# A change to a kernel

A Trainium2 kernel in raw Bass. Each change is traced through the code before it is run; then its result is given, and at the end why.

## The inputs

From the reference program:

~~~python
D_MODEL = 1024
BATCH = 1
SEQ = 256
DEPTH = 2
GRID_W = 64
CTX_LEN = 256
HEAD_DIM = 64
A_HEADS = (D_MODEL // HEAD_DIM) // 2
A_KV_HEADS = 2
A_WIDTH = A_HEADS * HEAD_DIM
B_HEADS = (D_MODEL // HEAD_DIM) // 2
B_WIDTH = B_HEADS * HEAD_DIM
DECAY_LORA = 64
ICLR_LORA = 64
GATE_LORA = 128
C_HEADS = D_MODEL // HEAD_DIM
C_KV_HEADS = 4
C_WIDTH = C_HEADS * HEAD_DIM
WINDOW = 128
Q_BLOCK = 128
D_FF = 2816
N_MOD = 9
ROPE_THETA = 10000.0
EPS = 1e-6
GN_EPS = 64e-5
NEG_BIG = -1e30
A_COLS = A_WIDTH + 2 * A_KV_HEADS * HEAD_DIM
A_SPLITS = (A_WIDTH, A_WIDTH + A_KV_HEADS * HEAD_DIM)
RWKV_COLS = 3 * B_WIDTH + 2 * DECAY_LORA + 2 * ICLR_LORA + GATE_LORA
RWKV_SPLITS = (B_WIDTH, 2 * B_WIDTH, 3 * B_WIDTH, 3 * B_WIDTH + 2 * DECAY_LORA,
               3 * B_WIDTH + 2 * DECAY_LORA + 2 * ICLR_LORA)
EVEN_COLS = A_COLS + RWKV_COLS
ODD_COLS = C_WIDTH + 2 * C_KV_HEADS * HEAD_DIM
ODD_SPLITS = (C_WIDTH, C_WIDTH + C_KV_HEADS * HEAD_DIM)
ATTN_QBLOCK = 128
def setup_inputs(seed=0):
    out = dict(first_inputs(seed))
    for name, value in second_inputs(seed + 1).items():
        if name != "x":
            out[name + "_2"] = value
    return out
def setup_inputs(seed=0):
    import zlib
    import numpy as np
    out = dict(_drawn_inputs(seed))
    spreads = {}
    factors = {'q_gain': 8.0,
     'k_gain': 8.0,
     'rwkv_w2': 4.206,
     'rwkv_k_k': 6.811,
     'rwkv_k_a': 4.948,
     'rwkv_gn_w': 8.0,
     'rwkv_gn_b': 8.0,
     'sink': 8.0,
     'l0_norm_2': 5.519,
     'l0_b_mod_2': 3.897,
     'l0_mla_q_norm_2': 8.0,
     'l0_mla_w_uq_2': 4.408,
     'l0_mla_kv_norm_2': 8.0,
     'l0_mlstm_conv_b_2': 64.0,
     'l0_mlstm_b_i_2': 63.922,
     'l0_mlstm_norm_2': 6.803,
     'l1_norm_2': 3.949,
     'l1_b_mod_2': 4.035,
     'l1_gla_norm_2': 8.0,
     'l1_na_rpb_2': 8.0}
    for name, (base, spread) in spreads.items():
        noise = np.random.default_rng([zlib.crc32(name.encode()), seed]).standard_normal(out[name].shape)
        drawn = base * np.exp(spread * noise) if base else spread * noise
        out[name] = __import__('jax').numpy.asarray(drawn.astype(out[name].dtype))
    for name, factor in factors.items():
        out[name] = (out[name] * factor).astype(out[name].dtype)
    return out
~~~

## The kernel

This version passes the check below. Parts that the changes do not touch are left out, as marked.

~~~python
from contextlib import ExitStack
import numpy as np
import concourse.bass as bass
from concourse import mybir
F32 = mybir.dt.float32
F32R = mybir.dt.float32r
I32 = mybir.dt.int32
ALU = mybir.AluOpType
ACT = mybir.ActivationFunctionType
AX = mybir.AxisListType
P = 128
D = 1024
KT = D // P
TC = 256
T = 2 * TC
TT = T // P
DFF = 2816
FT = DFF // P
GRID_W = 64
HD = 64
# ... lines 21 to 23 left out
RING = 4
# ... lines 25 to 29 left out
CTX, LAT, ALL = (0, TC), (TC, T), (0, T)
# ... lines 31 to 38 left out
TABLES = [("reset", T), ("ident64", HD), ("wmask", 2 * P), ("cosme", TC), ("sinme", TC), ("cosmo", TC), ("sinmo", TC), ("cosmk", TC),
# ... lines 40 to 64 left out
SLAB_AT, N_SLABS = offsets(SLABS)
MULTIPLIED = []
for stage, n in SLABS:
    MULTIPLIED += [(f"ffn_in{stage[-1]}", IN_SLABS), (f"ffn_out{stage[-1]}", OUT_SLABS)] if stage.startswith("ffn") else [(stage, n)]
DONE_AT, _ = offsets(MULTIPLIED)
SPLIT_AT, _ = offsets([(stage, n) for stage, (_, n) in DONE_AT.items()
                       if not stage.startswith(("mods", "mla_up"))])
FIRST_SPLITS = [stage for stage in SPLIT_AT if not stage.startswith("ffn_out")]
def gpsimd_splits(stage):
    return 0 if stage.startswith("ffn_out") else 2 if stage.endswith("_out") else 1
FIRST_AT, _ = offsets([(stage, gpsimd_splits(stage)) for stage in FIRST_SPLITS])
VECTOR_SPLIT_AT, _ = offsets([(stage, n - gpsimd_splits(stage)) for stage, (_, n) in SPLIT_AT.items()])
EARLY = -1
NORMS = [(ALL, 0, KT, 2, 0), (ALL, 3 * KT, 4 * KT, 2, 1), (ALL, 6 * KT, 7 * KT, 4, 2),
         (ALL, 72, 72 + KT, 2, 3), (ALL, 72 + 3 * KT, 72 + 4 * KT, 2, 4), (LAT, 72 + 6 * KT, 72 + 7 * KT, 4, 5),
         (ALL, 144, 144 + KT, 2, 7), (ALL, 168, 168 + KT, 4, 8)]
GAIN_NORMS = [("fgain", 0, 6), ("fn", 4, 9)]
# ... lines 82 to 93 stand in the diff
             ("l1_out", LAT, 168 + 2 * KT)]
# ... lines 95 to 101 stand in the diff
    if which == "odd":
        return [(t, qt) for t in range(8) for qt in (2, 3)]
    if which == "mla":
        return [(t, qt) for t in range(4) for qt in range(TT)]
    return [(t, qt) for t in range(4) for qt in (2, 3)]
def pairs_before(a):
    return sum(len(attention_pairs(which)) for which in ATTENTIONS[:a])
def build(nc, xin, ctx2, condrows, stream_k, stream_f, vecs, consts, tables, small, nabias, out):
    VO, NV = offsets(VECS)
    CO, NCST = offsets(CONSTS)
    TO, _ = offsets(TABLES)
    SO, NS = offsets(SMALL)
    with ExitStack() as ctx:
        def sb(name, shape):
            return ctx.enter_context(nc.sbuf_tensor(name, shape, F32))
        def sem(name):
            return ctx.enter_context(nc.semaphore(name))
        X = sb("residual_stream", [P, KT, T])
        with ExitStack() as shared:
            H_HI = shared.enter_context(nc.sbuf_tensor("input_hi", [P, KT, T], F32R))
            HID = shared.enter_context(nc.sbuf_tensor("hidden_hi_lo", [P, 44, T], F32R))
            shared.enter_context(nc.sbuf_tensor("hidden_work", [P, 6, T], F32))
            H_LO = shared.enter_context(nc.sbuf_tensor("input_lo", [P, KT, T], F32R))
            SPLIT = shared.enter_context(nc.sbuf_tensor("weights_hi_lo", [P, 2, 2, D], F32R))
        H = sb("mixer_io", [P, KT, T])
        BIG = sb("projections", [P, 30, T])
        WORK = sb("work", [P, 28, T])
# ... lines 129 to 140 left out
        banks = ctx.enter_context(nc.psum_tensor("bank", [P, 8, 512], F32))
        pb = [banks[:, i, :] for i in range(8)]
# ... lines 143 to 149 left out
        def C(name, i=0, n=None):
            o, w = CO[name]
            return cst[:, o + i:o + i + (w if n is None else n)]
        def TAB(name, i=0, n=None):
            first = {"cosme": "cosme", "sinme": "cosme", "cosmo": "cosme", "sinmo": "cosme", "cosmk": "cosme",
                     "sinmk": "cosme", "ident64": "reset"}.get(name, name)
            o, w = TO[name][0] - TO[first][0] + 3 * T, TO[name][1]
            return SPARE[:, :, :].rearrange("p a t -> p (a t)")[:, o + i:o + i + (w if n is None else n)]
# ... lines 158 to 160 left out
        def tiles(ap, n=P):
            return ap.rearrange("p (a n) -> p a n", n=n)
        def over(ap, n):
            return ap.unsqueeze(1).to_broadcast([ap.shape[0], n, ap.shape[1]])
        def tok(i):
            return slice(i * P, (i + 1) * P)
# ... lines 167 to 187 left out
        tables_loaded = sem("tables_loaded")
# ... lines 189 to 195 left out
        copied = [sem("tile_copied_by_scalar"), sem("tile_copied_by_vector")]
# ... lines 197 to 202 left out
        heads_ready = sem("heads_ready")
        values_ready = sem("values_by_token_ready")
# ... lines 205 to 209 left out
        turned_copied = sem("transposed_probs_copied")
        mixed = sem("values_mixed")
        mixed_copied = sem("mixed_values_copied")
        mixer_hi, mixer_split = sem("mixer_output_hi_ready"), sem("mixer_output_lo_ready")
        mixer_ready = sem("mixer_output_ready")
# ... lines 215 to 254 left out
        def split_product(pe, out, place, q, x_hi, x_lo, first, last):
            w, weights = slice(q * P, (q + 1) * P), split_place(place)
            pe.matmul(out, weights[:, 0, w], x_hi, start=first, stop=False)
            pe.matmul(out, weights[:, 0, w], x_lo, start=False, stop=False)
            return pe.matmul(out, weights[:, 1, w], x_hi, start=False, stop=last)
# ... lines 260 to 452 left out
        def gain_norm_scalar(act, g, x_ready, x0):
            _, bank, place = GAIN_NORMS[g]
            last_squares(act, LAT, x_ready, x0, None if g else "l0_in")
            root(act, LAT, bank, place)
        def gain_norm_tensor(pe, g):
            sum_squares(pe, LAT, *GAIN_NORMS[g][1:])
        def gain_norm_vector(dve, g):
            gain, bank, place = GAIN_NORMS[g]
            a, b = LAT
            if g == 0:
                first_splits_vector(dve, "l0_in")
            dve.wait_ge(rooted, place + 1)
# ... lines 465 to 480 stand in the diff
                pe.wait_ge(copied[who], linear_copies_before(p, who) - 1)
            first_products(pe, stage, norm, LINEAR_RUNS[p][0][1])
            run = 0
            for r, (steps, cols) in enumerate(LINEAR_RUNS[p]):
# ... lines 485 to 501 stand in the diff
                at = run
                while at < run + steps and at < 4:
                    step(at, None, cols)
                    if beside is not None and at:
                        next(beside, None)
                    at += 1
                turns = 0 if beside is not None else max(0, min(run + steps, n - 2) - at) // 4
# ... lines 509 to 520 left out
        def linear_out(at, i, a, b):
            return BIG[:, at, a:b] if i is None else BIG[:, bass.ds(i * 4 + at, 1), a:b].rearrange("p o t -> p (o t)")
        def linear_scalar(act, p, beside=None):
            stage, n, _ = LINEARS[p]
            n0, p0 = SLAB_AT[stage][0], DONE_AT[stage][0]
            def step(m, i, cols):
                a, b = cols
# ... lines 528 to 535 stand in the diff
            stage, n, _ = LINEARS[p]
            n0, p0, s0 = SLAB_AT[stage][0], DONE_AT[stage][0], SPLIT_AT[stage][0]
            def step(m, i, cols):
# ... lines 539 to 545 stand in the diff
                        dve.tensor_copy(out, pb[m % 4][:, a:b]).then_inc(copied[1], 1)
                    else:
                        dve.tensor_scalar(out, pb[m % 4][:, a:b], linear_scale(p, m), None, ALU.mult).then_inc(copied[1], 1)
            linear_steps(dve, p, step, beside)
        def all_copied(eng, p, who):
            eng.wait_ge(copied[who], linear_copies_before(p + 1, who))
        def add_tile(dve, cols, x, gate, bank, added):
            for s, p, q in segments(cols):
# ... lines 554 to 563 stand in the diff
                    pe.wait_ge(split_ready, i * 4 + (s0 + k - 1))
                    pe.wait_ge(mixer_added, i * 4 + (r * KT + k + 1))
                    for n, kt in enumerate(MIXER_ORDER[r]):
                        if k == 0:
                            pe.wait_ge(mixer_split, r * KT + n + 1)
                        mm = split_product(pe, pb[k][:, a:b], k, kt, OUT_HI[:, kt, a:b], OUT_LO[:, kt, a:b], n == 0,
                                           n == KT - 1)
                    mm.then_inc(slab_done, 1)
        def residual_scalar(act, r):
# ... lines 573 to 583 stand in the diff
                if m >= 3:
                    square_tile(act, (a, b), m - 3, mixer_added, x0)
        def residual_vector(dve, r):
# ... lines 587 to 595 stand in the diff
                    split_lo(dve, m, n0 + m + 2, s0 + m + 3)
# ... lines 597 to 599 left out
        def ffn_loop(eng, f, turn):
            n0, p0, turns = SLAB_AT[f"ffn{f}"][0], DONE_AT[f"ffn_in{f}"][0], FT // 2 - 1
# ... lines 602 to 645 left out
        def ffn_scalar(act, f):
# ... lines 647 to 649 left out
            def turn(i, n, p, t, each, first, last):
                for k in range(4):
# ... lines 652 to 657 left out
                    if k % 2:
                        act.wait_ge(hidden, counted(i, 2 + f * FT + t + j + 1, 2))
                        act.activation(hidden_tile(t + j, i, a, b), HIDDEN[:, j, a:b], ACT.Copy).then_inc(hidden_hi, 1)
# ... lines 661 to 674 left out
        def ffn_vector(dve, f):
# ... lines 676 to 678 left out
            def turn(i, n, p, t, each, first, last):
                for k in range(4):
# ... lines 681 to 690 left out
                    if k % 2:
                        dve.wait_ge(hidden_hi, counted(i, f * FT + t + j + 1, 2))
                        dve.tensor_tensor(hidden_tile(FT + t + j, i, a, b), HIDDEN[:, j, a:b],
                                          hidden_tile(t + j, i, a, b).bitcast(F32), ALU.subtract).then_inc(hidden_split, 1)
# ... lines 695 to 722 left out
        def attention_operands(which, t, b, qt):
# ... lines 724 to 727 left out
            if which == "odd":
                return BIG[rows, t, q], BIG[rows, 8 + t // 4, :], t // 4 * P + HD * b
            if which == "mla":
                return WORK[:, 2 * t + b, q], (EXTRA if b else WORK[:, 8:12, :])[:, t, :], t * P + HD * b
            return BIG[rows, 8 + t, q], BIG[rows, 12 + t, :], t * P + HD * b
# ... lines 733 to 746 stand in the diff
            n = len(pairs)
            pe.wait_ge(heads_ready, a + 1)
            pe.wait_ge(values_ready, a + 1)
            if which == "mla":
                pe.wait_ge(rope_spread, 8)
            for it in range(n + 3):
                if it < n:
                    t, qt = pairs[it]
                    nk = len(key_tiles(which, qt)) * P
                    if it >= 2:
                        pe.wait_ge(probs_ready, u0 + it - 1)
                    for b in range(2):
                        q, k, _ = attention_operands(which, t, b, qt)
                        mm = pe.matmul(pb[2 * (it % 2) + b][:, 0:nk], q, k[:, 0:nk], start=True, stop=True)
                    mm.then_inc(scores_ready, 1)
                u = it - 2
                if 0 <= u < n:
                    pe.wait_ge(probs_scaled, u0 + u + 1)
                    if u >= 1:
# ... lines 766 to 786 stand in the diff
            n = len(pairs)
            if which == "odd":
                dve.wait_ge(tables_loaded, 16 * 2)
            if which == "na":
                dve.wait_ge(nab_loaded, 16)
            for it in range(n + 4):
                if it < n:
                    t, qt = pairs[it]
                    nk = len(key_tiles(which, qt)) * P
                    sc, st = banks[:, 2 * (it % 2):2 * (it % 2) + 2, :], stat[:, it % 2, :, :]
# ... lines 797 to 803 stand in the diff
                        dve.tensor_tensor(sc[:, :, TC:T], sc[:, :, TC:T], bias, ALU.add)
                        dve.drain()
                    ins = dve.tensor_reduce(st[:, 0, :], sc[:, :, 0:nk], AX.X, ALU.max, negate=True)
                    if which == "odd":
# ... lines 808 to 817 left out
                if 0 <= u < n:
                    nk = len(key_tiles(which, pairs[u][1])) * P
                    st = stat[:, u % 2, :, :]
                    dve.wait_ge(probs_ready, u0 + u + 1)
                    if which == "odd":
                        dve.tensor_tensor(st[:, 4, :], st[:, 4, :], st[:, 3, :], ALU.add)
                        dve.drain()
                        if pairs[u][1] == 3:
                            dve.scalar_tensor_tensor(out=st[:, 4, :], in0=st[:, 2, :], scalar=C("padkeys"), in1=st[:, 4, :],
                                                     op0=ALU.mult, op1=ALU.add)
                            dve.drain()
# ... lines 829 to 850 stand in the diff
                    st = stat[:, it % 2, :, :]
                    act.wait_ge(max_ready, u0 + it + 1)
                    if it >= 2:
                        act.wait_ge(probs_turned, u0 + it - 1)
                    if which == "odd":
# ... lines 856 to 862 stand in the diff
                if 0 <= u < n:
                    nk = len(key_tiles(which, pairs[u][1])) * P
# ... lines 865 to 871 stand in the diff
        q_turned, q_rotated, k_turned = sem("query_half_ready"), sem("queries_rotated"), sem("key_half_ready")
# ... lines 873 to 876 left out
        def rotate(dve, jobs, scale, scratch, turned, late=False):
            for i, (x, bank, cos, sin) in enumerate(jobs):
                tmp = scratch[:, i, :]
                dve.scalar_tensor_tensor(out=tmp[:, 0:TC], in0=x[:, TC:T], scalar=scale, in1=cos, op0=ALU.mult,
                                         op1=ALU.mult)
                dve.wait_ge(turned, i + 1)
                dve.scalar_tensor_tensor(out=tmp[:, TC:T], in0=bank[:, TC:T], scalar=scale, in1=sin, op0=ALU.mult,
                                         op1=ALU.mult)
            dve.drain()
            for i, (x, _, _, _) in enumerate(jobs):
                if late:
                    dve.tensor_tensor(x[:, TC:TC + P], scratch[:, i, P:TC], scratch[:, i, TC + P:T], ALU.add)
                else:
                    dve.tensor_tensor(x[:, TC:T], scratch[:, i, 0:TC], scratch[:, i, TC:T], ALU.add)
        def turn_values(pe, src, n, bank0):
            for tt in range(TT):
                for j in range(n):
                    mm = pe.transpose(pb[bank0 + tt][:, j * P:(j + 1) * P], src[:, j, tt * P:(tt + 1) * P], C("ident"))
            return mm
        def even_heads_scalar(act):
# ... lines 897 to 905 left out
            for i in range(5):
                act.activation(pb[i][:, :], WORK[:, 20 + i, :], ACT.Exp, scale=-0.5).then_inc(qk_rooted, 1)
            act.wait_ge(values_turned, 1)
            act.activation(BIG[:, 28, :], pb[5][:, :], ACT.Copy).then_inc(values_ready, 1)
            for n in range(2):
                wkv_decays_scalar(act, n)
        def even_heads_tensor(pe):
# ... lines 913 to 915 left out
            for i in range(5):
                pe.wait_ge(qk_squared, i + 1)
                pe.matmul(pb[i][:, :], C("blk"), WORK[:, 20 + i, :], start=True, stop=True).then_inc(qk_summed, 1)
            for tt in range(TT):
                mm = pe.transpose(pb[5][:, tt * P:(tt + 1) * P], BIG[:, EVEN_Q + 5, tt * P:(tt + 1) * P], C("ident"))
            mm.then_inc(values_turned, 1)
            for i in range(5):
                pe.wait_ge(qk_normed, i + 1)
                pe.matmul(pb[i][:, TC:T], C("rot"), BIG[:, EVEN_Q + i, TC:T], start=True, stop=True).then_inc(qk_turned, 1)
        def even_heads_vector(dve):
            dve.wait_ge(tables_loaded, 16)
# ... lines 927 to 933 left out
            dve.drain()
# ... lines 935 to 961 stand in the diff
            all_copied(act, 2, 1)
# ... lines 963 to 965 left out
            for i, n in enumerate((3, 2)):
# ... lines 967 to 969 left out
                act.activation(pb[6 + i][:, :], WORK[:, 5 + i, :], ACT.Exp, scale=-0.5).then_inc(qk_rooted, 1)
# ... lines 971 to 973 left out
            for h in range(8):
                act.wait_ge(slab_done, UPD + h // 2 + 1)
                act.activation(WORK[:, h, :], pb[h][:, :], ACT.Copy, scale=96 ** -0.5).then_inc(q_copied, 1)
            act.wait_ge(slab_done, UPD + 5)
            for t in range(4):
                act.activation(WORK[0:HD, 8 + t, :], pb[t][0:HD, :], ACT.Copy)
                act.activation(EXTRA[HD:P, t, :], pb[t][HD:P, :], ACT.Copy).then_inc(k_copied, 1)
            act.wait_ge(values_turned, 3)
            for tt in range(TT):
                ins = act.activation(WORK[:, 12 + tt, :], pb[4 + tt][:, :], ACT.Copy)
            ins.then_inc(values_ready, 1)
            act.wait_ge(heads_ready, 3)
            for t in range(4):
                act.activation(WORK[HD:P, 8 + t, :], BIG[HD:P, 29, :], ACT.Copy).then_inc(rope_spread, 1)
        def mla_heads_tensor(pe):
# ... lines 989 to 991 left out
            pe.matmul(pb[5][0:ROWS, :], C("sel_f"), BIG[:, 29, :], start=True, stop=True).then_inc(gates_summed, 1)
# ... lines 993 to 1020 left out
            for h in range(8):
                pe.wait_ge(*((k_copied, h + 1) if h < 4 else (v_copied, h - 3)))
                pe.matmul(pb[h][:, TC:T], C("rotm"), WORK[:, h, TC:T], start=True, stop=True).then_inc(mq_turned, 1)
            pe.wait_ge(mq_rotated, 1)
            pe.matmul(pb[0][:, TC:T], C("rotm"), BIG[:, 29, TC:T], start=True, stop=True).then_inc(mk_turned, 1)
# ... lines 1026 to 1082 left out
        FACTORS = [[WORK[:, 12 + i, :] for i in range(3)], [SPARE[:, i, :] for i in range(3)]]
# ... lines 1084 to 1185 left out
        HALF = [slice(HD * i, HD * i + HD) for i in range(2)]
# ... lines 1187 to 1208 left out
        def wkv_scan_tensor(pe, d):
            for s, c in enumerate(chunk_order(d)):
                if s:
                    st = STATE[(s - 1) % 2]
                    pe.wait_ge(state_ready, NCH * d + s)
                    pairs = [(j, rows, slice(j * HD, (j + 1) * HD)) for j in range(4) for rows in HALF]
# ... lines 1215 to 1230 left out
        def wkv_start_tensor(pe, g):
# ... lines 1232 to 1239 left out
            def within(n):
                al, be, _ = FACTORS[n % 2]
# ... lines 1242 to 1248 left out
            def mixes(n, b):
                al, _, ka = FACTORS[n % 2]
# ... lines 1251 to 1290 left out
        def wkv_levels_tensor(pe, g):
            def square(bank, x, y):
                for i in range(2 * TT):
                    for half in HALF:
                        o = slice(i * HD, (i + 1) * HD)
                        mm = pe.matmul(pb[bank][half, o], x[half, o], y[half, o], start=True, stop=True)
                return mm
# ... lines 1298 to 1316 left out
        def wkv_ends_tensor(pe, g):
# ... lines 1318 to 1332 left out
            for u in range(2):
# ... lines 1334 to 1339 left out
                for tt in range(TT):
                    o = slice(4 * HD + tt * HD, 4 * HD + (tt + 1) * HD)
                    for half, hb in CORNERS:
                        ch = slice(n % 4 * P + hb * HD, n % 4 * P + hb * HD + HD)
# ... lines 1344 to 1698 left out
                ins = dve.tensor_copy(SELROW[:, 4 * d:4 * d + 4, :], along(C("ident", 32 * d, 4)[0:ROWS, :], P))
# ... lines 1700 to 1987 left out
        def gla_tensor(pe):
            pe.wait_ge(mixed_copied, pairs_before(4))
            def pairs(g):
# ... lines 1991 to 2019 left out
            def mix(g):
                early, late = (2, 3) if g < 2 else (3, 2)
# ... lines 2022 to 2044 left out
        def gla_scalar(act):
            def far(g):
# ... lines 2047 to 2050 left out
                act.activation(CTXA2[g % 2], banks[:, 4:6, :], ACT.Copy).then_inc(far_ready, 1)
# ... lines 2052 to 2057 left out
        def gla_vector(dve):
# ... lines 2059 to 2073 left out
            def add_output(g):
# ... lines 2075 to 2077 left out
                if g < 2:
                    dve.tensor_copy(y, tiles(pb[6][:, :], TC)).then_inc(gla_added, 1)
                else:
                    dve.tensor_tensor(y, y, tiles(pb[6][:, :], TC), ALU.add).then_inc(gla_added, 1)
# ... lines 2082 to 2099 left out
        def _(pe):
# ... lines 2101 to 2103 left out
            ffn_tensor(pe, 0)
            pe.wait_ge(consts_loaded, 16 * 2)
# ... lines 2106 to 2112 stand in the diff
            norm_tensor(pe, 2)
            ffn_tensor(pe, 1)
# ... lines 2115 to 2123 stand in the diff
            gain_norm_tensor(pe, 0)
# ... lines 2125 to 2138 stand in the diff
            gain_norm_tensor(pe, 1)
        @block.vector
        def _(dve):
# ... lines 2142 to 2144 left out
            ffn_vector(dve, 0)
            dve.wait_ge(consts_loaded, 16 * 2)
# ... lines 2147 to 2153 stand in the diff
            norm_vector(dve, 2, "ffn_in1")
            ffn_vector(dve, 1)
# ... lines 2156 to 2164 stand in the diff
            gain_norm_vector(dve, 0)
# ... lines 2166 to 2179 stand in the diff
            gain_norm_vector(dve, 1)
        @block.scalar
        def _(act):
            setup_scalar(act)
            inputs_scalar(act)
            norm_scalar(act, 0, "ffn_in0")
            ffn_scalar(act, 0)
# ... lines 2187 to 2193 stand in the diff
            norm_scalar(act, 2, "ffn_in1", mixer_added, 4 + 1)
            ffn_scalar(act, 1)
# ... lines 2196 to 2204 stand in the diff
            gain_norm_scalar(act, 0, ffn_added, 4 + 3 * KT + 1)
            act.wait_ge(ctx2_loaded, 16)
# ... lines 2207 to 2220 stand in the diff
            gain_norm_scalar(act, 1, mixer_added, 4 + 3 * KT + 1)
        def load_table(pool, first, last, stage):
            a, b = TO[first][0], sum(TO[last])
            pool.wait_ge(slab_done, sum(DONE_AT[stage]))
            pool.dma_start(SPARE[:, :, :].rearrange("p a t -> p (a t)")[:, 3 * T:3 * T + b - a], tables[:, a:b])\
                .then_inc(tables_loaded, 16)
        @block.gpsimd
        def _(pool):
# ... lines 2229 to 2243 left out
            pool.wait_ge(mixer_ready, KT)
# ... lines 2245 to 2251 left out
            pool.wait_ge(mod_read, MOD_BATCHES[4][1] - FIRST_MODS)
            pool.dma_start(EXTRA[:, :, :], condrows[:, 1, :]).then_inc(cond_loaded, 16)
# ... lines 2254 to 2260 stand in the diff
            add_squares_gpsimd(pool, NORMS[5][0], NORMS[5][4])
            first_splits_gpsimd(pool, "ffn_in3")
            norm_gpsimd(pool, 5)
            add_squares_gpsimd(pool, LAT, GAIN_NORMS[0][2])
# ... lines 2265 to 2277 left out
        def _(sp):
# ... lines 2279 to 2299 left out
            def load(n, src, i=None):
                if n >= RING:
                    left, count, step = last_read(n - RING)
                    sp.wait_ge(left, count if i is None else i * step + count)
                sp.dma_start(ring[:, n % RING, 0:src.shape[-1]], src).then_inc(slot_full[n % RING], 16)
            row = 0
            for stage, count in SLABS:
# ... lines 2307 to 2313 left out
                turns = (looped - first) // RING
# ... lines 2315 to 2334 left out
def shape_constants():
    p, f = np.arange(P)[:, None], np.arange(P)[None, :]
    c = {"ident": p == f, "blk": p // HD == f // HD, "ident64": p % 64 == np.arange(64)[None, :]}
    rot = np.zeros((P, P))
# ... lines 2339 to 2378 left out
def lay_out(a):
    heads = lambda order: np.concatenate([np.arange(h * HD, h * HD + HD) for h in order])
    even = heads([h for t in range(4) for h in (t, 4 + t)])
    odd = heads([h for q in range(2) for j in range(4) for h in (8 * q + j, 8 * q + 4 + j)])
# ... lines 2383 to 2386 left out
    def square(w):
        slabs_k.append(tiled(w))
# ... lines 2389 to 2409 left out
    square(np.concatenate([w[:, 768:], w[:, even], w[:, 512:768]], 1))
    w = a["even_w_out"][0]
    square(np.concatenate([w[even], w[512:]], 0))
# ... lines 2413 to 2419 stand in the diff
    c = np.arange(a["l0_w_in_2"].shape[1])
    krope, gates = c[640:672], c[2720:2736]
    square(padded(a["l0_w_in_2"], np.concatenate([c[0:640], c[672:2720], c[2736:3760], krope, gates, none(16), krope,
# ... lines 2423 to 2459 left out
    consts, tables = shape_constants()
    tok = lambda x: x[0].T.reshape(KT, P, TC).transpose(1, 0, 2)
# ... lines 2462 to 2487 left out
~~~

## The check

Each version is built for the chip and then run in the instruction-level simulator with its race detector on. The run must end, and the outputs must be finite and agree with the reference within bounds. A version can fail by a data race, a semaphore race, a deadlock, NaN or inf, wrong values, a read of memory that it has not written, or a refusal by the build. The simulator fills memory that was never written with NaN and refuses most reads of bytes that still belong to an earlier tile.

## Change 1, to the kernel above

~~~diff
--- before.py
+++ after.py
@@ -82,12 +82,16 @@
 FFN_BATCHES = (1, 3, 5)
 FFNS = [(ALL, 2 * KT), (ALL, 8 * KT), (ALL, 72 + 2 * KT), (LAT, 72 + 8 * KT)]
 LINEARS = [("even_in", 21, 1), ("odd_in", 12, 4), ("l0_in", 30, 6), ("l1_in", 29, 7)]
-LINEAR_RUNS = [[(13, ALL), (3, ALL), (3, ALL), (2, ALL)], [(8, LAT), (4, ALL)], [(30, ALL)], [(1, ALL), (4, ALL), (4, ALL), (4, LAT), (8, ALL), (8, LAT)]]
+LINEAR_RUNS = [[(13, ALL), (3, ALL), (3, ALL), (2, ALL)], [(4, ALL), (8, LAT)], [(30, ALL)], [(1, ALL), (4, ALL), (4, ALL), (4, LAT), (8, ALL), (8, LAT)]]
 QUERY_PLACES = (0, 1, 8, 9, 10, 11)
 def linear_place(p, m):
     if p == 0:
         return 7 + m
-    return ((m + 28) % 29) if p == 3 else m
+    return (m + 8) % 12 if p == 1 else (m + 28) % 29 if p == 3 else m
+def linear_bank(p, m):
+    return 7 if p == 1 and m >= 4 else m % 4
+def linear_copier(p, m):
+    return 0 if p == 1 and m >= 4 else m % 2
 def linear_scale(p, m):
     return HD ** -0.5 if p == 3 and linear_place(p, m) in QUERY_PLACES else 1.0
 RESIDUALS = [("even_out", ALL, 5 * KT), ("odd_out", LAT, 72 + 5 * KT), ("l0_out", ALL, 144 + 2 * KT),
@@ -95,7 +99,7 @@
 ATTENTIONS = ("even", "odd", "mla", "na")
 MIXER_ORDER = [tuple(range(KT)), tuple(range(KT)), tuple(range(KT)), (4, 5, 6, 7, 0, 1, 2, 3)]
 def linear_copies_before(p, who):
-    return 2 + sum((n + 1 - who) // 2 for _, n, _ in LINEARS[:p])
+    return 2 + sum(linear_copier(q, m) == who for q, (_, n, _) in enumerate(LINEARS[:p]) for m in range(n))
 def attention_pairs(which):
     if which == "even":
         return [(t, qt) for t in range(4) for qt in range(TT)]
@@ -465,16 +469,22 @@
             for kt in range(KT):
                 dve.scalar_tensor_tensor(out=X[:, kt, a:b], in0=X[:, kt, a:b], scalar=V(gain, kt),
                                          in1=pb[bank + 1][:, a:b], op0=ALU.mult, op1=ALU.mult).then_inc(scaled, 1)
-        def linear_tensor(pe, p, between=None):
+        def linear_copied(p, m):
+            who = linear_copier(p, m)
+            return copied[who], linear_copies_before(p, who) + sum(linear_copier(p, k) == who for k in range(m + 1))
+        def linear_tensor(pe, p, between=None, beside=None):
             stage, n, norm = LINEARS[p]
             def product(m, i, cols):
                 a, b = cols
                 c = VECTOR_SPLIT_AT[stage][0] + m
                 pe.wait_ge(split_ready, c if i is None else i * 4 + c)
-                c = linear_copies_before(p, m % 2) - 2 + m // 2 + 1
-                pe.wait_ge(copied[m % 2], c if i is None else i * 2 + c)
+                if linear_bank(p, m) == 7:
+                    pe.wait_ge(q_rotated, m - 4)
+                else:
+                    c = linear_copies_before(p, m % 2) - 2 + m // 2 + 1
+                    pe.wait_ge(copied[m % 2], c if i is None else i * 2 + c)
                 for kt in range(KT):
-                    mm = split_product(pe, pb[m % 4][:, a:b], EARLY if m == 2 else m, kt, H_HI[:, kt, a:b], H_LO[:, kt, a:b],
+                    mm = split_product(pe, pb[linear_bank(p, m)][:, a:b], EARLY if m == 2 else m, kt, H_HI[:, kt, a:b], H_LO[:, kt, a:b],
                                        kt == 0, kt == KT - 1)
                 mm.then_inc(slab_done, 1)
             for who in range(2):
@@ -485,17 +495,24 @@
                 m = max(run, 2)
                 while m < run + steps and m < 4:
                     product(m, None, cols)
+                    if beside is not None:
+                        next(beside, None)
                     m += 1
-                turns = max(0, run + steps - m) // 4
+                turns = 0 if beside is not None else max(0, run + steps - m) // 4
                 if turns:
                     with pe.Fori(0, turns) as i:
                         for k in range(4):
                             product(m + k, i, cols)
                 for k in range(m + 4 * turns, run + steps):
                     product(k, None, cols)
+                    if beside is not None:
+                        next(beside, None)
                 run += steps
                 if between is not None:
                     between(r)
+            if beside is not None:
+                for _ in beside:
+                    pass
         def linear_steps(eng, p, step, beside=None):
             n, run = LINEARS[p][1], 0
             for steps, cols in LINEAR_RUNS[p]:
@@ -528,8 +545,8 @@
                 act.wait_ge(slab_done, p0 + m + 1 if i is None else i * 4 + (p0 + m + 1))
                 if i is not None or 0 < m < n - 2:
                     split_hi(act, m, n0 + m + 2, D, i, 4)
-                if m % 2 == 0:
-                    act.activation(linear_out(linear_place(p, m), i, a, b), pb[m % 4][:, a:b], ACT.Copy,
+                if linear_copier(p, m) == 0:
+                    act.activation(linear_out(linear_place(p, m), i, a, b), pb[linear_bank(p, m)][:, a:b], ACT.Copy,
                                    scale=linear_scale(p, m)).then_inc(copied[0], 1)
             linear_steps(act, p, step, beside)
         def linear_vector(dve, p, beside=None):
@@ -539,7 +556,7 @@
                 a, b = cols
                 if i is not None or 0 < m < n - 2:
                     split_lo(dve, m, n0 + m + 2, s0 + m + 3 if i is None else i * 4 + (s0 + m + 3))
-                if m % 2:
+                if linear_copier(p, m):
                     dve.wait_ge(slab_done, p0 + m + 1 if i is None else i * 4 + (p0 + m + 1))
                     out = linear_out(linear_place(p, m), i, a, b)
                     if linear_scale(p, m) == 1.0:
@@ -554,10 +571,12 @@
                 ins = dve.scalar_tensor_tensor(out=x[:, p:q], in0=bank[:, p:q], scalar=gate[:, s:s + 1], in1=x[:, p:q],
                                                op0=ALU.mult, op1=ALU.add)
             ins.then_inc(added, 1)
-        OUT_HI, OUT_LO = HID[:, 0:KT, :], HID[:, KT:2 * KT, :]
+        def mixer_output(r):
+            return (BIG if r == 1 else H), *(HID[:, a:a + KT, :] for a in ((28, 36) if r == 1 else (0, KT)))
         def residual_tensor(pe, r):
             stage, (a, b), _ = RESIDUALS[r]
             s0 = VECTOR_SPLIT_AT[stage][0]
+            _, OUT_HI, OUT_LO = mixer_output(r)
             pe.wait_ge(first_ready, FIRST_AT[stage][0] + 2)
             with pe.Fori(0, KT // 4) as i:
                 for k in range(4):
@@ -573,11 +592,12 @@
             stage, (a, b), _ = RESIDUALS[r]
             n0, p0 = SLAB_AT[stage][0], DONE_AT[stage][0]
             x0 = 4 + r * KT + 1
+            OUT, OUT_HI, _ = mixer_output(r)
             for k in range(2):
                 first_split_scalar(act, stage, k)
             for n, kt in enumerate(MIXER_ORDER[r]):
                 act.wait_ge(mixer_ready, r * KT + n + 1)
-                act.activation(OUT_HI[:, kt, a:b], H[:, kt, a:b], ACT.Copy).then_inc(mixer_hi, 1)
+                act.activation(OUT_HI[:, kt, a:b], OUT[:, kt, a:b], ACT.Copy).then_inc(mixer_hi, 1)
             for m in range(2, KT):
                 act.wait_ge(slab_done, p0 + m - 1)
                 split_hi(act, m, n0 + m)
@@ -587,9 +607,10 @@
             stage, cols, gate = RESIDUALS[r]
             a, b = cols
             n0, p0, s0 = SLAB_AT[stage][0], DONE_AT[stage][0], SPLIT_AT[stage][0]
+            OUT, OUT_HI, OUT_LO = mixer_output(r)
             for n, kt in enumerate(MIXER_ORDER[r]):
                 dve.wait_ge(mixer_hi, r * KT + n + 1)
-                dve.tensor_tensor(OUT_LO[:, kt, a:b], H[:, kt, a:b], OUT_HI[:, kt, a:b].bitcast(F32), ALU.subtract)\
+                dve.tensor_tensor(OUT_LO[:, kt, a:b], OUT[:, kt, a:b], OUT_HI[:, kt, a:b].bitcast(F32), ALU.subtract)\
                    .then_inc(mixer_split, 1)
             for m in range(KT):
                 if m + 2 < KT:
@@ -733,14 +754,21 @@
         def attention_values(which, tile, ch):
             if which == "even":
                 return BIG[:, 28, tile * P + ch:tile * P + ch + HD]
+            if which == "odd":
+                return BIG[:, 20 + tile, ch:ch + HD]
             return WORK[:, 12 + tile, ch:ch + HD]
         def key_tiles(which, qt):
             if which == "odd":
                 return (0, 1, 3)
             return (0, 1) if qt < 2 else (0, 1, 2, 3)
         EVEN_Q = 22
-        PROBS = [WORK[:, 24 + 2 * i:26 + 2 * i, :] for i in range(2)]
-        TURNED = [WORK[:, 20 + 2 * i:22 + 2 * i, :] for i in range(2)]
+        ODD_MASK = BIG[:, 24, 0:TC]
+        def attention_probs(which, u):
+            return BIG[:, 12 + u % 2 * 2:14 + u % 2 * 2, :] if which == "odd" else WORK[:, 24 + u % 2 * 2:26 + u % 2 * 2, :]
+        def attention_turned(which, u):
+            return BIG[:, 16 + u % 2 * 2:18 + u % 2 * 2, :] if which == "odd" else WORK[:, 20 + u % 2 * 2:22 + u % 2 * 2, :]
+        def mix_bank(which, u):
+            return pb[6] if which == "odd" else pb[6 + u % 2]
         def attend_tensor(pe, a):
             which, u0 = ATTENTIONS[a], pairs_before(a)
             pairs = attention_pairs(which)
@@ -766,21 +794,24 @@
                         pe.wait_ge(turned_copied, u0 + u)
                     for b in range(2):
                         for i in range(len(key_tiles(which, pairs[u][1]))):
-                            mm = pe.transpose(pb[4 + b][:, tok(i)], PROBS[u % 2][:, b, tok(i)], C("ident"))
+                            mm = pe.transpose(pb[4 + b][:, tok(i)], attention_probs(which, u)[:, b, tok(i)], C("ident"))
                     mm.then_inc(probs_turned, 1)
                 u = it - 3
                 if 0 <= u < n:
                     t, qt = pairs[u]
                     keys = key_tiles(which, qt)
                     pe.wait_ge(turned_copied, u0 + u + 1)
-                    if u >= 2:
+                    if which == "odd" and u >= 1:
+                        pe.wait_ge(mixed_copied, u0 + u)
+                    elif u >= 2:
                         pe.wait_ge(mixed_copied, u0 + u - 1)
                     for i, tile in enumerate(keys):
                         for b in range(2):
                             ch = attention_operands(which, t, b, qt)[2]
-                            mm = pe.matmul(pb[6 + u % 2][HD * b:HD * b + HD, 0:P], attention_values(which, tile, ch),
-                                           TURNED[u % 2][:, b, tok(i)], start=i == 0, stop=i == len(keys) - 1)
+                            mm = pe.matmul(mix_bank(which, u)[HD * b:HD * b + HD, 0:P], attention_values(which, tile, ch),
+                                           attention_turned(which, u)[:, b, tok(i)], start=i == 0, stop=i == len(keys) - 1)
                     mm.then_inc(mixed, 1)
+                yield
         def attend_vector(dve, a):
             which, u0 = ATTENTIONS[a], pairs_before(a)
             pairs = attention_pairs(which)
@@ -797,7 +828,7 @@
                     sink = vec[:, VO["sink"][0] + 8 * (t // 4) + t % 4:][:, 0:5:4]
                     dve.wait_ge(scores_ready, u0 + it + 1)
                     if which == "odd":
-                        dve.tensor_tensor(sc[:, :, TC:nk], sc[:, :, TC:nk], over(TAB("wmask", (qt - 2) * P, P), 2), ALU.add)
+                        dve.tensor_tensor(sc[:, :, TC:nk], sc[:, :, TC:nk], over(ODD_MASK[:, (qt - 2) * P:(qt - 1) * P], 2), ALU.add)
                         dve.drain()
                     if which == "na":
                         bias = WORK[:, 0:8, :].rearrange("p a (b k) -> p (a b) k", k=TC)[:, 2 * it:2 * it + 2, :]
@@ -829,22 +860,26 @@
                     dve.reciprocal(st[:, 1, :], st[:, 4, :])
                     dve.drain()
                     for b in range(2):
-                        probs = PROBS[u % 2][:, b, 0:nk]
+                        probs = attention_probs(which, u)[:, b, 0:nk]
                         ins = dve.tensor_scalar(probs, probs, st[:, 1, b:b + 1], None, ALU.mult)
                     ins.then_inc(probs_scaled, 1)
                 u = it - 4
-                if 0 <= u < n:
+                if 0 <= u < n and which != "odd":
                     t, qt = pairs[u]
                     dve.wait_ge(mixed, u0 + u + 1)
                     dve.tensor_copy(H[:, t + (4 if which == "na" else 0), qt * P:qt * P + P], pb[6 + u % 2][:, 0:P])\
                        .then_inc(mixed_copied, 1)
-            if which == "odd":
-                dve.drain().then_inc(mixer_ready, KT)
+                yield
         def attend_scalar(act, a):
             which, u0 = ATTENTIONS[a], pairs_before(a)
             pairs = attention_pairs(which)
             n = len(pairs)
-            for it in range(n + 2):
+            for it in range(n + 4):
+                u = it - 4
+                if 0 <= u < n and which == "odd":
+                    t, qt = pairs[u]
+                    act.wait_ge(mixed, u0 + u + 1)
+                    act.activation(BIG[:, t, qt * P:qt * P + P], pb[6][:, 0:P], ACT.Copy).then_inc(mixed_copied, 1)
                 if it < n:
                     t, qt = pairs[it]
                     nk = len(key_tiles(which, qt)) * P
@@ -856,7 +891,7 @@
                         first = 0 if qt == 3 else 1
                         act.activation(st[:, 2 + first:4, :], st[:, first:2, :], ACT.Exp)
                     for b in range(2):
-                        ins = act.activation(PROBS[it % 2][:, b, 0:nk], pb[2 * (it % 2) + b][:, 0:nk], ACT.Exp,
+                        ins = act.activation(attention_probs(which, it)[:, b, 0:nk], pb[2 * (it % 2) + b][:, 0:nk], ACT.Exp,
                                              bias=st[:, 0, b:b + 1], accum_out=st[:, 4, b:b + 1])
                     ins.then_inc(probs_ready, 1)
                 u = it - 2
@@ -865,7 +900,8 @@
                     act.wait_ge(probs_turned, u0 + u + 1)
                     if u >= 2:
                         act.wait_ge(mixed, u0 + u - 1)
-                    act.activation(TURNED[u % 2][:, :, 0:nk], banks[:, 4:6, 0:nk], ACT.Copy).then_inc(turned_copied, 1)
+                    act.activation(attention_turned(which, u)[:, :, 0:nk], banks[:, 4:6, 0:nk], ACT.Copy).then_inc(turned_copied, 1)
+                yield
         qk_squared, qk_summed, qk_rooted = sem("head_or_rank_squared"), sem("head_or_rank_squares_summed"), sem("head_or_rank_rms_ready")
         qk_normed, qk_turned = sem("head_or_rank_normed"), sem("head_rotated_half_ready")
         values_turned = sem("values_transposed")
@@ -935,27 +971,82 @@
             rotate(dve, [(BIG[:, EVEN_Q + i, :], pb[i], C("cosa"), C("sina")) for i in range(5)], 1.0, WORK[:, 20:25, :],
                    qk_turned)
             dve.drain().then_inc(heads_ready, 1)
-        def odd_heads_tensor(pe):
-            all_copied(pe, 1, 0)
-            all_copied(pe, 1, 1)
-            for i in range(8):
-                pe.matmul(pb[i][:, TC:T], C("rot"), BIG[:, i, TC:T], start=True, stop=True).then_inc(q_turned, 1)
-            pe.wait_ge(q_rotated, 1)
-            for i in range(2):
-                pe.matmul(pb[i][:, TC:T], C("rot"), BIG[:, 8 + i, TC:T], start=True, stop=True).then_inc(k_turned, 1)
-            turn_values(pe, BIG[:, 10:12, :], 2, 2).then_inc(values_turned, 1)
-        def odd_heads_vector(dve):
-            all_copied(dve, 1, 0)
-            rotate(dve, [(BIG[:, i, :], pb[i], C("cosa"), C("sina")) for i in range(8)], HD ** -0.5, WORK[:, 0:8, :], q_turned)
-            dve.drain().then_inc(q_rotated, 1)
-            rotate(dve, [(BIG[:, 8 + i, :], pb[i], C("cosa"), C("sina")) for i in range(2)], 1.0, WORK[:, 0:2, :], k_turned,
-                   late=True)
-            dve.drain().then_inc(heads_ready, 1)
-        def odd_heads_scalar(act):
-            act.wait_ge(values_turned, 2)
-            for tt in range(TT):
-                ins = act.activation(WORK[:, 12 + tt, 0:2 * P], pb[2 + tt][:, 0:2 * P], ACT.Copy)
-            ins.then_inc(values_ready, 1)
+        def odd_beside_tensor(pe):
+            attention = attend_tensor(pe, 1)
+            yield
+            yield
+            for s in range(8):
+                if s:
+                    next(attention)
+                else:
+                    for m in range(4):
+                        pe.wait_ge(*linear_copied(1, m))
+                    for i in range(2):
+                        pe.matmul(pb[4][:, i * TC:(i + 1) * TC], C("rot"), BIG[:, 8 + i, TC:T], start=True, stop=True)\
+                          .then_inc(k_turned, 1)
+                    for i, tt in enumerate((0, 1, 3)):
+                        for j in range(2):
+                            o = i % 2 * TC + j * P
+                            mm = pe.transpose(pb[5 + i // 2][:, o:o + P], BIG[:, 10 + j, tt * P:(tt + 1) * P], C("ident"))
+                    mm.then_inc(values_turned, 1)
+                pe.wait_ge(*linear_copied(1, 4 + s))
+                pe.matmul(pb[7][:, 0:TC], C("rot"), BIG[:, s, TC:T], start=True, stop=True).then_inc(q_turned, 1)
+                if s:
+                    next(attention)
+                yield
+            pe.wait_ge(q_rotated, 8)
+            yield from attention
+        def odd_beside_vector(dve):
+            attention = attend_vector(dve, 1)
+            def rotate_key(i):
+                x, tmp = BIG[:, 8 + i, :], BIG[:, 26 + i, :]
+                dve.wait_ge(*linear_copied(1, i))
+                dve.scalar_tensor_tensor(out=tmp[:, 0:P], in0=x[:, TC + P:T], scalar=1.0, in1=C("cosa")[:, P:TC],
+                                         op0=ALU.mult, op1=ALU.mult)
+                dve.wait_ge(k_turned, i + 1)
+                dve.scalar_tensor_tensor(out=tmp[:, P:TC], in0=pb[4][:, i * TC + P:(i + 1) * TC], scalar=1.0,
+                                         in1=C("sina")[:, P:TC], op0=ALU.mult, op1=ALU.mult)
+                dve.drain()
+                dve.tensor_tensor(x[:, TC:TC + P], tmp[:, 0:P], tmp[:, P:TC], ALU.add)
+            def rotate_query(s):
+                x, tmp = BIG[:, s, TC:T], BIG[:, 25 + s % 2, :]
+                dve.wait_ge(*linear_copied(1, 4 + s))
+                dve.scalar_tensor_tensor(out=tmp[:, 0:TC], in0=x, scalar=HD ** -0.5, in1=C("cosa"), op0=ALU.mult,
+                                         op1=ALU.mult)
+                dve.wait_ge(q_turned, s + 1)
+                dve.scalar_tensor_tensor(out=tmp[:, TC:T], in0=pb[7][:, 0:TC], scalar=HD ** -0.5, in1=C("sina"),
+                                         op0=ALU.mult, op1=ALU.mult)
+                dve.drain()
+                dve.tensor_tensor(x, tmp[:, 0:TC], tmp[:, TC:T], ALU.add).then_inc(q_rotated, 1)
+            for _ in range(3):
+                yield
+            for s in range(8):
+                if s:
+                    next(attention)
+                else:
+                    for i in range(2):
+                        rotate_key(i)
+                    dve.drain().then_inc(heads_ready, 1)
+                rotate_query(s)
+                if s:
+                    next(attention)
+                yield
+            yield from attention
+        def odd_beside_scalar(act):
+            attention = attend_scalar(act, 1)
+            for _ in range(3):
+                yield
+            for s in range(8):
+                if s:
+                    next(attention)
+                    next(attention)
+                else:
+                    act.wait_ge(values_turned, 2)
+                    act.activation(BIG[:, 20:22, 0:TC], tiles(pb[5][:, :], TC), ACT.Copy)
+                    act.activation(BIG[:, 23, 0:TC], pb[6][:, 0:TC], ACT.Copy).then_inc(values_ready, 1)
+                yield
+            yield from attention
+            act.drain().then_inc(mixer_ready, KT)
         UP0, UPD = SLAB_AT["mla_up"][0], DONE_AT["mla_up"][0]
         def mla_heads_scalar(act):
             act.preload_act_table_set(LN_EXP)
@@ -2106,7 +2197,8 @@
             norm_tensor(pe, 1)
             linear_tensor(pe, 0, lambda r: wkv_ahead_tensor(pe, r))
             even_heads_tensor(pe)
-            attend_tensor(pe, 0)
+            for _ in attend_tensor(pe, 0):
+                pass
             wkv_tensor(pe)
             wkv_readout_tensor(pe)
             residual_tensor(pe, 0)
@@ -2115,9 +2207,7 @@
             norm_tensor(pe, 3)
             ffn_tensor(pe, 2)
             norm_tensor(pe, 4)
-            linear_tensor(pe, 1)
-            odd_heads_tensor(pe)
-            attend_tensor(pe, 1)
+            linear_tensor(pe, 1, beside=odd_beside_tensor(pe))
             residual_tensor(pe, 1)
             norm_tensor(pe, 5)
             ffn_tensor(pe, 3)
@@ -2125,14 +2215,16 @@
             norm_tensor(pe, 6)
             linear_tensor(pe, 2)
             mla_heads_tensor(pe)
-            attend_tensor(pe, 2)
+            for _ in attend_tensor(pe, 2):
+                pass
             mlstm_tensor(pe)
             readout_tensor(pe, 0)
             residual_tensor(pe, 2)
             norm_tensor(pe, 7)
             linear_tensor(pe, 3, lambda r: gla_gates_tensor(pe) if r == 1 else None)
             na_heads_tensor(pe)
-            attend_tensor(pe, 3)
+            for _ in attend_tensor(pe, 3):
+                pass
             gla_tensor(pe)
             readout_tensor(pe, 1)
             residual_tensor(pe, 3)
@@ -2147,7 +2239,8 @@
             norm_vector(dve, 1, "even_in")
             linear_vector(dve, 0, wkv_ahead_vector(dve))
             even_heads_vector(dve)
-            attend_vector(dve, 0)
+            for _ in attend_vector(dve, 0):
+                pass
             wkv_vector(dve)
             wkv_readout_vector(dve)
             residual_vector(dve, 0)
@@ -2156,9 +2249,7 @@
             norm_vector(dve, 3, "ffn_in2")
             ffn_vector(dve, 2)
             norm_vector(dve, 4, "odd_in")
-            linear_vector(dve, 1)
-            odd_heads_vector(dve)
-            attend_vector(dve, 1)
+            linear_vector(dve, 1, odd_beside_vector(dve))
             residual_vector(dve, 1)
             norm_vector(dve, 5, "ffn_in3")
             ffn_vector(dve, 3)
@@ -2166,14 +2257,16 @@
             norm_vector(dve, 6, "l0_in")
             linear_vector(dve, 2)
             mla_heads_vector(dve)
-            attend_vector(dve, 2)
+            for _ in attend_vector(dve, 2):
+                pass
             mlstm_vector(dve)
             readout_vector(dve, 0)
             residual_vector(dve, 2)
             norm_vector(dve, 7, "l1_in")
             linear_vector(dve, 3, gla_ahead_vector(dve))
             na_heads_vector(dve)
-            attend_vector(dve, 3)
+            for _ in attend_vector(dve, 3):
+                pass
             gla_vector(dve)
             readout_vector(dve, 1)
             residual_vector(dve, 3)
@@ -2187,7 +2280,8 @@
             norm_scalar(act, 1, "even_in", ffn_added, 4 + 1)
             linear_scalar(act, 0, wkv_ahead_scalar(act))
             even_heads_scalar(act)
-            attend_scalar(act, 0)
+            for _ in attend_scalar(act, 0):
+                pass
             wkv_scalar(act)
             wkv_readout_scalar(act)
             residual_scalar(act, 0)
@@ -2196,9 +2290,7 @@
             norm_scalar(act, 3, "ffn_in2", ffn_added, 4 + KT + 1)
             ffn_scalar(act, 2)
             norm_scalar(act, 4, "odd_in", ffn_added, 4 + 2 * KT + 1)
-            linear_scalar(act, 1)
-            odd_heads_scalar(act)
-            attend_scalar(act, 1)
+            linear_scalar(act, 1, odd_beside_scalar(act))
             residual_scalar(act, 1)
             norm_scalar(act, 5, "ffn_in3", mixer_added, 4 + KT + 1)
             ffn_scalar(act, 3)
@@ -2207,14 +2299,16 @@
             norm_scalar(act, 6, "l0_in", scaled, GAIN_NORMS[0][2] * KT + 1)
             linear_scalar(act, 2)
             mla_heads_scalar(act)
-            attend_scalar(act, 2)
+            for _ in attend_scalar(act, 2):
+                pass
             mlstm_scalar(act)
             readout_scalar(act, 0)
             residual_scalar(act, 2)
             norm_scalar(act, 7, "l1_in", mixer_added, 4 + 2 * KT + 1)
             linear_scalar(act, 3, gla_ahead_scalar(act))
             na_heads_scalar(act)
-            attend_scalar(act, 3)
+            for _ in attend_scalar(act, 3):
+                pass
             gla_scalar(act)
             readout_scalar(act, 1)
             residual_scalar(act, 3)
@@ -2254,7 +2348,7 @@
             add_squares_gpsimd(pool, NORMS[4][0], NORMS[4][4])
             first_splits_gpsimd(pool, "odd_in")
             norm_gpsimd(pool, 4)
-            load_table(pool, "wmask", "wmask", "odd_in")
+            pool.dma_start(ODD_MASK, tables[:, TO["wmask"][0]:sum(TO["wmask"])]).then_inc(tables_loaded, 16)
             first_splits_gpsimd(pool, "odd_out")
             pool.wait_ge(scaled, 5 * KT)
             pool.dma_start(X[:, :, 0:TC], ctx2).then_inc(ctx2_loaded, 16)
@@ -2413,7 +2507,7 @@
     ffn(1, a["ffn_in"][0, 1], a["ffn_out"][0, 1])
     ffn(2, a["ffn_in"][1, 0], a["ffn_out"][1, 0])
     w = a["odd_w_in"][0]
-    square(np.concatenate([w[:, odd], w[:, 1024:]], 1))
+    square(np.concatenate([w[:, 1024:], w[:, odd]], 1))
     square(a["odd_w_out"][0][odd])
     ffn(3, a["ffn_in"][1, 1], a["ffn_out"][1, 1])
     none = lambda n: np.full(n, -1)
~~~

### Trace

1. Hunks in order.
- `LINEAR_RUNS[1]` becomes (4, ALL), (8, LAT). `linear_place`, `linear_bank` and `linear_copier` put K and V tiles m=0..3 in BIG 8..11, and query tiles m=4..11 in BIG 0..7 through bank 7, copied by ScalarE.
- `linear_copies_before` is recounted, and `linear_tensor` gains `beside` and a `q_rotated` wait.
- `mixer_output` makes odd use BIG as output, with HID 28..43 for hi/lo.
- Odd probabilities move to BIG 12..15, turned ones to 16..19, values to 20, 21, 23, the mask to 24, and scratch to 25..27. Mixes use bank 6.
- The attend functions become generators, and ScalarE copies odd mixes and raises `mixer_ready`.
- `odd_beside_*` replace `odd_heads_*`. They put the key half-turns in bank 4, values in banks 5 and 6, and query turns in bank 7.
- The mask DMA loses its `slab_done` wait, and the odd weight columns are reordered.

2. Aliasing. `shared` closes before H, BIG and WORK are taken. If the space is reused in order, H lies on H_HI, BIG j on HID j for j<30, WORK 0..13 on HID 30..43, WORK 14..19 on hidden_work, and WORK 20..27 on H_LO. Do the new buffers touch live H_HI or H_LO during odd_in? All of them are in BIG 12..27, so no. HID 28..43 is BIG 28..29 and WORK 0..13, disjoint from outputs BIG 0..7.

3. Mask DMA. It writes BIG 24 after `norm_gpsimd(pool, 4)`. HID 24 was last read by ffn 2, whose sums feed norm 4. The norm body is left out, but its data dependence runs through `ffn_added`. The DMA raises `tables_loaded` to 32, and odd attention waits for `16 * 2`. The width is 2P = 256 = TC, so it fits.

4. Counts. `linear_copies_before(1, ·)` gives 2+11=13 and 2+10=12, as before. Odd adds 10 and 2 where it added 6 and 6. Product m=2 waits for `copied[0]` at 13-2+1+1=13, and m=3 for `copied[1]` at 12. `linear_copied(1, 4)` is 13+3=16 on ScalarE. These are consistent.

5. Weights. K and V are 512 columns (4 tiles) and go to (m+8)%12 = 8..11. Queries m=4..11 go to 0..7. The reordered concatenation matches.

6. Interleave on TensorE. `next(beside)` after products 2 and 3 meets the two bare yields. After product 4 comes s=0, and after product 11 comes s=7. The other engines call it after steps 1, 2 and 3 (three yields), so if the left-out tail loop calls it per step, s=0 follows step 4. At s, attention runs it=2s-2 and 2s-1, both with t=s-1. Product 4+s has waited for `q_rotated >= s`, so query tile s-1 is rotated. The last pairs, 14 and 15, follow `pe.wait_ge(q_rotated, 8)`.

7. Is there a cycle? Take s=3. TensorE's it=4 mixes u=1 and waits for `mixed_copied` 17, which is mix 0, copied by ScalarE at the start of its it=4. That comes after step 7, which needs product 7, already issued, and the ring load for its weight split. ScalarE's wait there is for `mixed` 17, from TensorE it=3. DVE's `rotate_query(3)` needs `q_turned` 4, issued after TensorE it=4. ScalarE it=5 needs DVE's maximum after that rotation. Every edge points backward. At the tail u=15, ScalarE copies at it=19, inside `range(n + 4)`. No deadlock is visible.

8. Bank 6 is reused after `mixed_copied, u0 + u`. Its first use follows `values_ready` 2, which is attached after both value copies; ScalarE is strict FIFO. Bank 7: the query turn waits for `linear_copied(1, 4 + s)`, and the next product waits for `q_rotated`. This closes even though the columns are disjoint.

9. Bank 4 at s=0. TensorE runs
`pe.matmul(pb[4][:, i * TC:(i + 1) * TC], C("rot"), BIG[:, 8 + i, TC:T], ...)` with `.then_inc(k_turned, 1)`
for i=0 and then i=1, with no wait between. DVE does `dve.wait_ge(k_turned, i + 1)` and reads `pb[4][:, i * TC + P:(i + 1) * TC]`. Could DVE read for i=0 while TensorE writes for i=1? `k_turned` reaches 1 at completion of matmul 0. DVE then reads columns 128..255 on 128 partitions. Matmul 1 writes columns 256..511 of the same 2 KiB bank on the same partitions. Its only prior waits are on copies of tiles 0..3, all before matmul 0. Nothing orders the two.

10. Do disjoint columns rescue it? The Trainium skill's PSUM page says a TensorE write and a VectorE read in one bank and quadrant collide even at different columns, and that this raises PSUM_COLLISION and can corrupt the read. The replaced code used `pb[i]`, two different banks, so its early wake was harmless. `start=True` of matmul 1 clears bits, not data, so finite values alone would not show it.

11. Can DVE be late by chance? Before the wait it has the split of step 4 and one 128-column product, which needs tile 0's copy; neither waits for matmul 1. TensorE waits for tiles 0..3 first, but that does not order matmul 1 before DVE's read.

12. Remaining places. Values: tt 0, 1 and 3 go to bank 5 at 0 and 256 and bank 6 at 0, and are copied to BIG 20, 21, 23, matching `attention_values`. The key sum uses cosine and sine columns P..TC and writes TC..TC+P, as `late` did. Query scratch 25/26 alternates, with drains between. The ScalarE output to BIG t overwrites query columns already read, ordered by `mixed`. `mixer_ready` still rises by KT after a drain. The bodies of `first_splits_gpsimd` and `first_products` are left out.

13. Weighing. Counts, layouts and the engine interleave hold. The one unordered pair is TensorE's second key turn against DVE's read of the first in bank 4. The forecast is a PSUM bank conflict, reported as a data race. The doubt is whether the detector counts same-bank, disjoint-column accesses; if it does not, the version should pass.

Verdict before the run: it fails with a data race (chance of passing: 37 in 100).

### Result

The version failed with a data race.

~~~text
PsumBankConflict: PSUM bank conflict (core 0): DVE READ(bank) and the earlier PE WRITE(bank) both use PSUM bank 4, partitions 0-31, and nothing orders them: the earlier instruction is PE instruction #9844 and engine DVE is only synchronized with PE instructions through #9843.
Prior Instruction I-7219 :  PE Matmult out=[dt.float32@bank_set+2304:[[4096, 128], [1, 256]]] in=[dt.float32@projections_set+4864:[[15360, 128], [1, 256]], dt.float32@constants_set+256:[[4225, 128], [1, 128]]] start_tensor_calc=True stop_tensor_calc=True tile_size=(128, 128) tile_position=(0, 0)  update:S[key_half_ready]++1
Current Instruction I-12800 : DVE TensorScalarPtr wait:S[key_half_ready]>=1 out=[dt.float32@projections_set+13440:[[15360, 128], [1, 128]]] in=[dt.float32@bank_set+2176:[[4096, 128], [1, 128]], 1, dt.float32@constants_set+4096:[[4225, 128], [1, 128]]] op0=AluOpType.mult reverse0=False op1=AluOpType.mult reverse1=False apply_transpose=False is_tensor_scalar_addr=False is_scalar_tensor_tensor=True is_tensor_tensor_scan=False negate_second_output=False 
~~~

## Trying a fix

Step 9 found this fault. PE #9844 is the second key turn, writing bank 4 from byte 2304; DVE I-12800 holds `key_half_ready` >= 1, covers PE only through #9843, and reads that bank from byte 2176. Its read must wait for both turns.

~~~diff
--- before.py
+++ after.py
@@ -1004,5 +1004,5 @@
                 dve.scalar_tensor_tensor(out=tmp[:, 0:P], in0=x[:, TC + P:T], scalar=1.0, in1=C("cosa")[:, P:TC],
                                          op0=ALU.mult, op1=ALU.mult)
-                dve.wait_ge(k_turned, i + 1)
+                dve.wait_ge(k_turned, 2)
                 dve.scalar_tensor_tensor(out=tmp[:, P:TC], in0=pb[4][:, i * TC + P:(i + 1) * TC], scalar=1.0,
                                          in1=C("sina")[:, P:TC], op0=ALU.mult, op1=ALU.mult)
~~~

Both key turns finish before VectorE touches bank 4, and the next TensorE write there, a transpose in odd attention, follows `heads_ready` and `probs_scaled`. The second turn needs nothing from `rotate_key`, so the longer wait closes no cycle, and `k_turned` reaches exactly 2. Banks 5, 6 and 7 look ordered as printed. What remains is a fault behind this one, most likely in buffer reuse that rests on left-out lines. Chance of passing: 82 in 100.

The patched version passed the check.

The run confirms that the wait for 2 orders both reads of bank 4; the patched version was not run on a chip. The patch cures the fault. It gives up the overlap of key 0's read with the second turn, which one bank cannot allow. The try's "from byte 2304" and "from byte 2176" are wrong: these count 4-byte elements, 4 × 512 + 256 and 4 × 512 + 128. The forecast's doubt rested on left-out lines; no second fault appeared.

## Why change 1 failed

The deciding rule is per bank and 32-partition quadrant, so disjoint columns give no protection; the Trainium skill's PSUM page states it. The removed `odd_heads_tensor` wrote `pb[i]`, separate banks, so its early wake was safe.

A chip could be harmed too (not run): the PSUM page reports that such an overlap raises PSUM_COLLISION and that colliding reads mostly return wrong data.

The trace in hindsight. The forecast was right. Step 9 decided it, and step 10 gave the bank rule; both hold.

The doubt in step 13, whether the detector counts "same-bank, disjoint-column accesses", is settled: it does. The pass of the patched version supports the finding in step 7 that "No deadlock is visible", at least in the simulator. Steps 3, 6 and 12 rested partly on left-out lines: the norm body, the tail loop of `linear_steps` and the first-split bodies. The trace named no second fault, and the patched version showed none.

To carry over. When outputs that had a PSUM bank each are packed into one bank, check that each VectorE or ScalarE access to the bank is ordered against every TensorE write of the group in the same 32-partition quadrants, not only against the write of its own columns. The access may wait for the write, as in the patch, or the later write may wait for the access.
